# A change to a kernel

A Trainium2 kernel in raw Bass. Each change is traced through the code before it is run; then its result is given, and at the end why.

## The inputs

From the reference program:

~~~python
D_MODEL = 1024
BATCH = 1
SEQ = 512
DEPTH = 2
D_MIX = D_MODEL
HEAD_DIM = 64
H_FOX = 6
FOX_W = H_FOX * HEAD_DIM
CONV_GROUPS = 4
CONV_W = CONV_GROUPS * HEAD_DIM
CONV_K = 3
H_MLA = 6
Q_LORA = 256
KV_LORA = 256
QK_NOPE = 64
QK_ROPE = 32
V_DIM = 64
MLA_W = H_MLA * V_DIM
N_OUT_HEADS = D_MIX // HEAD_DIM
IN_W = 3 * FOX_W + H_FOX + 3 * CONV_W + Q_LORA + KV_LORA + QK_ROPE
ROPE_THETA = 10000.0
Q_BLOCK = 128
D_FF = 2816
N_EXPERTS = 8
TOP_K = 2
D_EXPERT = 3584
MOE_BLOCK = 128
N_DENSE = (DEPTH + 1) // 2
N_MOE = DEPTH // 2
ALPHA = (2 * DEPTH) ** 0.25
BETA = (8 * DEPTH) ** -0.25
LN_EPS = 1e-5
RMS_EPS = 1e-6
kernel_name = 'hybrid_fox_conv_mla_deepnorm_moe'
_drawn_inputs = setup_inputs
def setup_inputs(seed: int = 0) -> dict:
    key = jax.random.key(seed)
    ks = jax.random.split(key, 24)
    def nrm(k, shape, scale):
        return jax.random.normal(k, shape, jnp.float32) * scale
    return {
        'x': nrm(ks[0], (BATCH, SEQ, D_MODEL), 1.0),
        'c': nrm(ks[1], (BATCH, D_MODEL), 1.0),
        'w_mod': nrm(ks[2], (DEPTH, D_MODEL, 6 * D_MODEL), 0.3 * D_MODEL ** -0.5),
        'b_mod': nrm(ks[3], (DEPTH, 6 * D_MODEL), 0.02),
        'w_in': nrm(ks[4], (DEPTH, D_MODEL, IN_W), D_MODEL ** -0.5),
        'b_fgate': jnp.linspace(1.0, 5.0, H_FOX, dtype=jnp.float32)[None, :] + nrm(ks[5], (DEPTH, H_FOX), 0.1),
        'w_conv': nrm(ks[6], (DEPTH, CONV_K, CONV_W), CONV_K ** -0.5),
        'q_norm_g': 1.0 + nrm(ks[7], (DEPTH, Q_LORA), 0.02),
        'kv_norm_g': 1.0 + nrm(ks[8], (DEPTH, KV_LORA), 0.02),
        'w_uq': nrm(ks[9], (DEPTH, Q_LORA, H_MLA * (QK_NOPE + QK_ROPE)), Q_LORA ** -0.5),
        'w_ukv': nrm(ks[10], (DEPTH, KV_LORA, H_MLA * (QK_NOPE + V_DIM)), KV_LORA ** -0.5),
        'head_norm_g': 1.0 + nrm(ks[11], (DEPTH, D_MIX), 0.02),
        'w_o': nrm(ks[12], (DEPTH, D_MIX, D_MODEL), BETA * D_MIX ** -0.5),
        'ln1_g': 1.0 + nrm(ks[13], (DEPTH, D_MODEL), 0.02),
        'ln1_b': nrm(ks[14], (DEPTH, D_MODEL), 0.02),
        'ln2_g': 1.0 + nrm(ks[15], (DEPTH, D_MODEL), 0.02),
        'ln2_b': nrm(ks[16], (DEPTH, D_MODEL), 0.02),
        'ffn_w_gate': nrm(ks[17], (N_DENSE, D_MODEL, D_FF), D_MODEL ** -0.5),
        'ffn_w_up': nrm(ks[18], (N_DENSE, D_MODEL, D_FF), D_MODEL ** -0.5),
        'ffn_w_down': nrm(ks[19], (N_DENSE, D_FF, D_MODEL), BETA * D_FF ** -0.5),
        'router_w': nrm(ks[20], (N_MOE, D_MODEL, N_EXPERTS), D_MODEL ** -0.5),
        'exp_w_gate': nrm(ks[21], (N_MOE, N_EXPERTS, D_MODEL, D_EXPERT), D_MODEL ** -0.5),
        'exp_w_up': nrm(ks[22], (N_MOE, N_EXPERTS, D_MODEL, D_EXPERT), D_MODEL ** -0.5),
        'exp_w_down': nrm(ks[23], (N_MOE, N_EXPERTS, D_EXPERT, D_MODEL), BETA * D_EXPERT ** -0.5),
    }
def setup_inputs(seed=0):
    import zlib
    import numpy as np
    out = dict(_drawn_inputs(seed))
    spreads = {}
    factors = {'q_norm_g': 8.0, 'kv_norm_g': 5.372, 'head_norm_g': 4.138}
    for name, (base, spread) in spreads.items():
        noise = np.random.default_rng([zlib.crc32(name.encode()), seed]).standard_normal(out[name].shape)
        drawn = base * np.exp(spread * noise) if base else spread * noise
        out[name] = jnp.asarray(drawn.astype(out[name].dtype))
    for name, factor in factors.items():
        out[name] = (out[name] * factor).astype(out[name].dtype)
    return out
~~~

## The kernel

This version passes the check below. Parts that the changes do not touch are left out, as marked.

~~~python
import concourse.bass as bass
from concourse import mybir
from contextlib import ExitStack
P = 128
T, D = 512, 1024
TC, DC = T // P, D // P
NL = 2
HEADS, HD = 6, 64
KQ_MLA = 96
ROPE = 32
IN_W = 2470
FF, FE, NE = 2816, 3584, 8
# ... lines 13 to 16 left out
ZF, ZB, ZC, ZH, ZQ, ZK, ZR_ = 0, 6, 262, 518, 774, 1030, 1286
ZW = IN_W - Z0
C_ID, C_ONE, C_TRI, C_STRI, C_MASK, C_COS, C_SIN, C_IOTA, C_REV, C_ROW, C_EPS = (
    0, 128, 256, 384, 512, 640, 704, 768, 1280, 1288, 1296)
C_W = 1300
RING = 6
UNIT = 1024
PER_LAYER = 20 + 4 + 8
FFN_G, EXP_G = FF // 256, FE // 256
# ... lines 26 to 30 left out
def program(nc, a, out, ybuf):
# ... lines 32 to 34 left out
    MUL, ADD, SUB, MAX, MIN = ALU.mult, ALU.add, ALU.subtract, ALU.max, ALU.min
    ctx = ExitStack()
    with ctx:
        start = (nc.sbuf_base + 31) // 32 * 32
        used = [start]
        def at(name, shape, dt, offset=None):
            size = 4
            for n in shape[1:]:
                size *= n
            if offset is None:
                offset = used[0]
                used[0] += (size + 31) // 32 * 32
            return nc.alloc_sbuf_tensor_at(name, shape, dt, offset=offset)
        sems = {}
        def sem(name):
            if name not in sems:
                sems[name] = ctx.enter_context(nc.semaphore(name))
            return sems[name]
        X = at("X", [P, TC, D], fp32)
        XL = at("XL", [P, TC, D], f32r, start)
        HTH = at("HTH", [P, DC, T], f32r)
        hth_at = start + 16384
        HTL = at("HTL", [P, DC, T], f32r)
        htl_at = hth_at + 16384
        RAW = [at(f"RAW{i}", [P, UNIT], fp32) for i in range(RING)]
        WH = [at(f"WH{i}", [P, UNIT], f32r) for i in range(RING)]
        WL = [at(f"WL{i}", [P, UNIT], f32r) for i in range(RING)]
        CST = at("CST", [P, C_W], fp32)
# ... lines 63 to 69 left out
        CACT = at("CACT", [P, DC], fp32)
        VCOL = at("VCOL", [P, 24], fp32)
        MODC = at("MODC", [P, 2 * NL * 2, DC], fp32)
        BF = at("BF", [P, NL, HEADS], fp32)
        sel_at = used[0]
        FG = at("FG", [P, 4, TC * HEADS], fp32)
# ... lines 76 to 86 left out
        RW = at("RW", [P, DC, NE], fp32)
# ... lines 88 to 96 left out
        QA = at("QA", [P, HEADS, TC, KQ_MLA], fp32)
        KA = at("KA", [P, HEADS, TC, KQ_MLA], fp32)
        VA = at("VA", [P, HEADS, TC, HD], fp32)
        zr_at = used[0]
        ZR = at("ZR", [P, TC, ZW], fp32)
        oa_at = used[0]
        OA = at("OA", [P, TC, 16, HD], fp32)
        assert used[0] <= nc.sbuf_usable_end, (used[0], nc.sbuf_usable_end)
# ... lines 105 to 112 stand in the diff
        SK = [at(f"SK{i}", [P, TC, KQ_MLA], fp32, zr_at + 3072 * i + 1536) for i in range(2)]
        PR = [at(f"PR{i}", [P, T], fp32, zr_at + 6144 + 2048 * i) for i in range(2)]
        PTS = [at(f"PTS{i}", [P, T], fp32, zr_at + 10240 + 2048 * i) for i in range(2)]
        RTMP = at("RTMP", [P, 4, HEADS * TC * 16], fp32, zr_at + 14336)
        WCV = at("WCV", [P, 3, 256], fp32, oa_at + 8192)
        OSQ = at("OSQ", [P, TC, D], fp32, arena)
# ... lines 119 to 122 left out
        LT = [at(f"LT{i}", [P, D], fp32, arena + 16384 + 4096 * i) for i in range(2)]
        LNR = at("LNR", [P, 2, D], fp32, arena + 24576)
        YT = at("YT", [P, TC, D], fp32, arena + 28672)
        XH = at("XH", [P, TC, D], f32r, arena + 45056)
        YG = [[at(f"YG{i}{j}", [P, D], fp32, arena + 8192 * i + 4096 * j) for j in range(2)] for i in range(2)]
        assert arena + 45056 + 16384 <= nc.sbuf_usable_end
        PS = ctx.enter_context(nc.psum_tensor("PS", [P, 8, 512], fp32))
        w_in = a["w_in"].rearrange("l (k p) n -> l p k n", p=P)
        w_mod = a["w_mod"].rearrange("l (k p) n -> l p k n", p=P)
# ... lines 132 to 134 left out
        x_d = a["x"].rearrange("b (i p) d -> p (b i) d", p=P)
# ... lines 136 to 140 left out
        raw_ready = [sem(f"raw_ready{i}") for i in range(RING)]
        rounded, split, unit_used = sem("rounded"), sem("split"), sem("unit_used")
        def load(eng, c, d6, src, k, n):
            if c >= RING:
                eng.wait_ge(split, c - RING + 1 + RING * d6)
            dst = RAW[c % RING][:, 0:k * n].rearrange("p (k n) -> p k n", k=k)
            eng.dma_start(dst, src).then_inc(raw_ready[c % RING], 16)
        def round_unit(eng, c, d6, n=UNIT):
            s = c % RING
            eng.wait_ge(raw_ready[s], 16 * (c // RING + 1 + d6))
            if c >= RING:
                eng.wait_ge(unit_used, c - RING + 1 + RING * d6)
            eng.copy(WH[s][:, 0:n], RAW[s][:, 0:n]).then_inc(rounded, 1)
        def rest_unit(eng, c, d6, n=UNIT):
            s = c % RING
            eng.wait_ge(rounded, c + 1 + RING * d6)
            eng.tensor_tensor(WL[s][:, 0:n], RAW[s][:, 0:n], WH[s][:, 0:n].bitcast(fp32), SUB).then_inc(split, 1)
# ... lines 158 to 164 left out
        te_t, te_a, te_h, te_l = sem("te_transposed"), sem("te_scaled"), sem("te_rounded"), sem("te_split")
        TE = {}
# ... lines 167 to 170 left out
        def te_scale(eng, m, md, bank, n, scale, bias=0.0):
            eng.wait_ge(te_t, m + 1 + md)
            if m >= 2:
                eng.wait_ge(te_l, m - 1 + md)
            eng.activation(TMP[:, m % 2, 0:n], PS[:, bank, 0:n], ACT.Identity, bias=bias, scale=scale).then_inc(te_a, 1)
        def te_split(eng, m, md, k, n):
# ... lines 177 to 179 left out
            eng.tensor_tensor(HTL[:, k, 0:n], TMP[:, m % 2, 0:n], HTH[:, k, 0:n].bitcast(fp32), SUB).then_inc(te_l, 1)
        def te_transposes(eng, m, bank, srcs):
            for i, s in enumerate(srcs):
                ins = eng.transpose(PS[:, bank, i * P:(i + 1) * P], s, ident)
            ins.then_inc(te_t, 1)
        sel_done, gathered, xg_a, xg_v = (sem(s) for s in ("selected", "rows_gathered", "rows_out_act", "rows_out_dve"))
        def block_select(eng, e, j, first=False):
# ... lines 187 to 200 left out
        def block_rows(eng, e, j, bank, h):
            eng.wait_ge(gathered, 4 * e + j + 1)
            eng.wait_ge(te_t, TE_X + 2 * (4 * e + j))
            dst, src = XG[:, h * 512:(h + 1) * 512], PS[:, bank + h, :]
            (eng.copy(dst, src) if h == 0 else eng.tensor_copy(dst, src)).then_inc(xg_v if h else xg_a, 1)
        def block_turn(eng, e, j, bank):
            for h, done in enumerate((xg_a, xg_v)):
# ... lines 208 to 210 left out
                ins.then_inc(te_t, 1)
        def block_scale(eng, e, j, bank):
            for h in range(2):
                m = TE_X + 2 * (4 * e + j) + h
                eng.wait_ge(te_t, m + 1)
                eng.wait_ge(te_l, m - 1)
                for k in range(4):
                    ins = eng.activation(TMP[:, h, k * P:(k + 1) * P], PS[:, bank + h, k * P:(k + 1) * P], ACT.Identity,
                                         bias=shift_col(1, 1, 4 * h + k), scale=scale_col(1, 1, 4 * h + k))
                ins.then_inc(te_a, 1)
        def block_split(eng, e, j):
            for h in range(2):
# ... lines 223 to 228 left out
                eng.tensor_tensor(lo, t, hi.bitcast(fp32), SUB).then_inc(te_l, 1)
        def no_blocks(eng, e, blocks, *counts):
            if blocks < 4:
                for s, base, k in counts:
# ... lines 233 to 264 stand in the diff
            if q % 3 == 2:
                for h in range(2):
                    ins = eng.matmul(PS[:, bank + h, :], ones, MACC[q % 2][:, h * 512:(h + 1) * 512],
                                     start=True, stop=True)
            else:
                for j in range(DC):
                    ins = eng.matmul(PS[:, bank, j:j + 1], MACC[q % 2][:, j * P:(j + 1) * P], ones[:, 0:1],
                                     start=True, stop=True)
            ins.then_inc(mod_red, 1)
        def mod_take(eng, q, bank):
            l, s = divmod(q, 6)
            eng.wait_ge(mod_red, q + 1)
            if s % 3 == 2:
                ins = eng.tensor_scalar(GB[:, s // 3, :], PS[:, bank:bank + 2, :], 1.0, None, ADD)
            else:
                ins = eng.tensor_scalar(MODC[:, 4 * l + 2 * (s // 3) + s % 3, :], PS[:, bank, 0:DC],
                                        float(s % 3), None, ADD)
            ins.then_inc(mod_out, 1)
        def shift_col(l, j, k):
# ... lines 284 to 290 stand in the diff
        ssq, rstd_s, rstd, cn_done, kr_done = (sem(s) for s in ("ct_squares", "ct_sqrt", "ct_rstd", "ct_norm", "k_rope"))
        conv_done, wcv_load, uc, shifted, pool_step = (sem(s) for s in ("conv", "wconv_load", "conv_u", "conv_shifted", "pool_step"))
        up_out, rope_done = sem("up_out"), sem("roped")
        ones_set = sem("ones_set")
        A = {s: sem("att_" + s) for s in ("staged", "tq", "tk", "qev", "kev", "score", "mask", "max", "exp", "tp", "pev", "pv", "rd", "oev")}
        osq, on_sum, on_sqrt, on_rd, on_done = (sem("on_" + s) for s in ("sq", "sum", "sqrt", "rd", "done"))
        ln_v, ln_s, ln_n, ln_x, lnr_load = (sem("ln_" + s) for s in ("var", "sqrt", "norm", "x", "rows"))
# ... lines 298 to 300 left out
        def ATT(l, g):
            return HEADS * (2 * l + g)
        def stage_head(eng, hb, h, p, K, wait):
            if wait:
                eng.wait_ge(A["tk"], hb - 1)
            eng.tensor_copy(SQ[p][:, :, 0:K], QA[:, ds(h, 1), :, 0:K])
            eng.tensor_copy(SK[p][:, :, 0:K], KA[:, ds(h, 1), :, 0:K]).then_inc(A["staged"], 1)
        def att_tq(eng, hb, p, K, first=False):
# ... lines 309 to 319 left out
        def att_score(eng, hb, i, p, K, first=False):
# ... lines 321 to 326 left out
        def att_tp(eng, hb, i, wait=True):
# ... lines 328 to 342 left out
        def att_pe(eng, l, g):
# ... lines 344 to 364 left out
            if g == 0:
                eng.wait_ge(gate_q, 2 * (l + 1))
                eng.wait_ge(te_l, TE["c", l] + 4)
# ... lines 368 to 378 left out
        def att_act(eng, l, g):
            K, b = (HD + 2, KQ_MLA)[g], ATT(l, g)
# ... lines 381 to 383 left out
            def exp(hb, i, p, wait=True):
# ... lines 385 to 388 left out
                eng.activation(PR[i % 2][:, 0:n], PS[:, i, 0:n], ACT.Exp, bias=NM[:, p, i:i + 1],
# ... lines 390 to 396 left out
            def head(hb, p, last=False, first=False):
# ... lines 398 to 401 left out
                if not last:
                    qev(hb + 1, 1 - p)
                exp(hb, 2, p)
                pev(hb, 1, w)
# ... lines 406 to 413 stand in the diff
                head(b + 1 + 2 * it, 1)
                head(b + 2 + 2 * it, 0)
            head(b + 5, 1, last=True)
        def att_dve(eng, l, g):
            K, b = (HD + 2, KQ_MLA)[g], ATT(l, g)
# ... lines 419 to 421 left out
            def soft(hb, i, p):
                eng.wait_ge(A["score"], 4 * hb + i + 1)
                diag = PS[:, i, i * P:(i + 1) * P]
                eng.tensor_tensor(diag, diag, CST[:, C_MASK:C_MASK + P], ADD).then_inc(A["mask"], 1)
                eng.wait_ge(A["mask"], 4 * hb + i + 1)
                eng.tensor_reduce(NM[:, p, i:i + 1], PS[:, i, 0:(i + 1) * P], AX.X, MAX, negate=True).then_inc(A["max"], 1)
            def take(hb, h, p):
# ... lines 429 to 431 left out
                o = PS[:, 7, p * 256:(p + 1) * 256].rearrange("p (i d) -> p i d", d=HD)
                eng.tensor_tensor(OA[:, :, ds(h + HEADS * g, 1), :], o, RD[:, p, :].unsqueeze(2).to_broadcast([P, TC, HD]),
                                  MUL).then_inc(A["oev"], 1)
# ... lines 435 to 450 left out
        def att_pool(eng, l, g):
            K, b = (HD + 2, KQ_MLA)[g], ATT(l, g)
            if g == 0:
                eng.wait_ge(z_out, 20 * (l + 1))
                eng.wait_ge(gate_q, 2 * (l + 1))
# ... lines 456 to 464 left out
        def ln_dve(eng, n, src, ready, dst_last=None):
            def tail(i):
# ... lines 467 to 470 left out
                eng.tensor_tensor(X[:, i, :], X[:, i, :], LNR[:, 0, :], MUL).then_inc(ln_aff, 1)
                eng.wait_ge(ln_aff, m + 1)
                eng.tensor_tensor(X[:, i, :], X[:, i, :], LNR[:, 1, :], ADD).then_inc(ln_x, 1)
            for i in range(TC):
# ... lines 475 to 479 left out
                eng.tensor_tensor(t[:, :].rearrange("p (a b) -> p a b", a=2), src(i),
                                  GB[:, n % 2, :].rearrange("p (a b) -> p a b", a=2), MUL).then_inc(ln_bn, 1)
                eng.wait_ge(ln_bn, 5 * m + 1)
                eng.scalar_tensor_tensor(out=X[:, i, :], in0=X[:, i, :], scalar=ALPHA, in1=t[:, :],
                                         op0=MUL, op1=ADD).then_inc(ln_bn, 1)
                eng.wait_ge(ln_bn, 5 * m + 2)
                for h in range(2):
                    eng.bn_stats(BNS[:, i % 2, 6 * h:6 * h + 6], X[:, i, h * 512:(h + 1) * 512]).then_inc(ln_bn, 1)
# ... lines 488 to 495 left out
                eng.scalar_tensor_tensor(out=LNS[:, i % 2, 1:2], in0=MV[:, i % 2, 0:1], scalar=-1.0,
                                         in1=LNS[:, i % 2, 0:1], op0=MUL, op1=MUL).then_inc(ln_v, 1)
# ... lines 498 to 500 left out
        def ln_act(eng, n):
            for i in range(TC):
                m = 4 * n + i
                eng.wait_ge(ln_bn, 5 * m + 5)
                eng.activation(LNS[:, i % 2, 0:1], MV[:, i % 2, 1:2], ACT.Sqrt, bias=CST[:, C_EPS:C_EPS + 1]).then_inc(ln_s, 1)
# ... lines 506 to 508 left out
        def ln_rows(eng, n):
            l, w = divmod(n, 2)
            if w == 0:
                eng.wait_ge(A["oev"], ATT(l, 1) + HEADS)
# ... lines 513 to 516 left out
            for j, name in enumerate((f"ln{w + 1}_g", f"ln{w + 1}_b")):
                eng.dma_start(LNR[:, j, :], a[name][l:l + 1, :].to_broadcast([P, D])).then_inc(lnr_load, 16)
        silu_done, hm_done, hh_done, hl_done = (sem(s) for s in ("silu", "h_product", "h_rounded", "h_split"))
# ... lines 520 to 535 left out
        def swi_pe(eng, sw, N, next_block=lambda sw: None):
            small = N <= 256
            xh, xl = HTH, HTL
            def gate_up(g, units, first):
                for w in range(2):
                    for half in range(2):
                        c, d = units(2 * w + half)
                        if half == 0 and not first:
                            eng.wait_ge(hm_done if w else silu_done, sw.gb + g)
# ... lines 545 to 590 left out
        def swi_act(eng, sw, N, next_block=lambda sw: None):
            def rounded_h(g):
                eng.wait_ge(hm_done, sw.gb + g + 1)
# ... lines 594 to 623 left out
        def swi_dve(eng, sw, N, next_select=lambda sw: None, next_block=lambda sw: None):
            small = N <= 256
            def product(g):
                eng.wait_ge(silu_done, sw.gb + g + 1)
                up = PS[:, 2:4, 0:N]
                eng.tensor_tensor(SIL[:, :, 0:N], SIL[:, :, 0:N], up, MUL).then_inc(hm_done, 1)
            def low_h(g):
                eng.wait_ge(hh_done, sw.gb + g + 1)
                eng.tensor_tensor(HAL[:, :, 0:N], SIL[:, :, 0:N], HAH[:, :, 0:N].bitcast(fp32), SUB).then_inc(hl_done, 1)
            def take_down(g, units):
                for dc in range(DC):
                    eng.wait_ge(dpart, DC * (sw.gb + g) + dc + 1)
                    eng.tensor_tensor(ACC[:, dc, 0:N], ACC[:, dc, 0:N], PS[:, 4 + dc % 4, 0:N], ADD).then_inc(dtaken, 1)
# ... lines 637 to 676 left out
        def narrow_pe(eng, sw):
            def gate_up(g, units, w, first):
                for half in range(2):
                    c, d = units(2 * w + half)
                    if half == 0 and not first:
                        eng.wait_ge(hm_done if w else silu_done, sw.gb + g)
# ... lines 683 to 690 left out
            def turn(g):
                eng.wait_ge(hm_done, sw.gb + g + 1)
# ... lines 693 to 754 left out
        def narrow_dve(eng, sw):
            def product(g, up):
                eng.wait_ge(silu_done, sw.gb + g + 1)
                eng.wait_ge(unit_used, up)
                eng.tensor_tensor(SIL[:, 0, 0:256], SIL[:, 0, 0:256], PS[:, 2, 0:256], MUL).then_inc(hm_done, 1)
            def low_h(g):
                eng.wait_ge(hh_done, sw.gb + g + 1)
                eng.tensor_tensor(HAL[:, :, 0:P], PS[:, 1, 0:256].rearrange("p (f n) -> p f n", n=P),
                                  HAH[:, :, 0:P].bitcast(fp32), SUB).then_inc(hl_done, 1)
# ... lines 764 to 787 left out
        def swi_load(eng, kind, sw):
            up, dn = up_w[kind], dn_w[kind]
            e = sw.e
            def gu(units, g):
                for w in range(2):
                    for half in range(2):
                        load(eng, *units(2 * w + half), up[w][:, ds(e * DC + 4 * half, 4), ds(g * 256, 256)], 4, 256)
            def dn_(units, g):
                for fc in range(2):
                    load(eng, *units(4 + fc), dn[:, ds(e * 2 * sw.G + 2 * g + fc, 1), :], 1, D)
# ... lines 798 to 802 left out
        def by_width(eng, count, body, widths=WIDTHS):
# ... lines 804 to 812 left out
        def units_ahead(eng, e, part):
            with eng.If(e < NE - 1):
                for j in range(AHEAD):
                    part(eng, SWI_BASE[1] + j, EXP_G * (e + 1))
        def expert(eng, engine_body):
            with eng.Fori(0, NE) as e:
                count = eng.value_load(CNT[0:1, ds(e, 1)], min_val=0, max_val=T)
                sw = Swi(SWI_BASE[1], EXP_G, FFN_G, 1, e, AHEAD)
                by_width(eng, count, lambda N: engine_body(sw, e, N))
# ... lines 822 to 842 stand in the diff
                for half in range(2):
                    for u in range(4):
                        if l == 0 and half == 1 and u == 2:
                            sp.wait_ge(zero_done, 1)
                            for q in range(4):
                                rows = ybuf.rearrange("(q p r) d -> q p (r d)", q=4, p=P)[q].rearrange("p (r d) -> p r d", d=512)
                                sp.dma_start(rows, ZERO[:, :].bitcast(fp32).unsqueeze(1).to_broadcast([P, 16, 512])
                                             ).then_inc(y_st, 16)
                        load(sp, b + 24 + 4 * half + u, 0, w_o[l, :, O_CHUNKS[u], half * 512:(half + 1) * 512], 2, 512)
                if l == 0:
                    swi_load(sp, 0, Swi(SWI_BASE[0], FFN_G, 0, 0))
                else:
                    with sp.Fori(0, NE) as e:
                        swi_load(sp, 1, Swi(SWI_BASE[1], EXP_G, FFN_G, 1, e))
            for i in range(TC):
                sp.wait_ge(ln_x, 12 + i + 1)
                sp.dma_start(out_d[:, i, :], X[:, i, :]).then_inc(sem("out_stored"), 16)
            sp.wait_ge(sem("out_stored"), 16 * TC)
        @block.gpsimd
        def _(pool):
            step = [0]
            def link(ins):
                step[0] += 1
                ins.then_inc(pool_step, 1)
                pool.wait_ge(pool_step, step[0])
            mod_load(pool, 0)
            mod_load(pool, 1)
            for l in range(NL):
                if l:
                    pool.wait_ge(ln_x, 8)
                pool.memset(QA[:, :, :, HD + 1:HD + 2], 1.0)
# ... lines 874 to 884 stand in the diff
                pool.memset(U1[0:1, 0, :], 0.0)
                pool.memset(U2[0:2, 0, :], 0.0)
                link(pool.tensor_tensor(ZCc, ZCc, Zh, MUL))
                for s, U in ((1, U1), (2, U2)):
                    pool.dma_start(U[s:112 + s, :, :], ZR[0:112, :, ZC:ZC + 256]).then_inc(shifted, 16)
                    pool.dma_start(U[112 + s:P, :, :], ZR[112:P - s, :, ZC:ZC + 256]).then_inc(shifted, 16)
                    pool.dma_start(U[0:s, 1:TC, :], ZR[P - s:P, 0:TC - 1, ZC:ZC + 256]).then_inc(shifted, 16)
                oc = OA[:, :, 12:16, :].rearrange("p i h d -> p i (h d)")
# ... lines 893 to 899 stand in the diff
                link(pool.tensor_tensor(U2[:, :, :], U2[:, :, :], tap(0), MUL))
                link(pool.tensor_tensor(Zh, Zh, U1[:, :, :], ADD))
                link(pool.tensor_tensor(Zh, Zh, U2[:, :, :], ADD))
                pool.tensor_tensor(oc, Zh, Zb, MUL).then_inc(conv_done, 1)
                pool.wait_ge(conv_done, l + 1)
                att_pool(pool, l, 0)
# ... lines 906 to 911 stand in the diff
            for i in range(TC):
                if i >= 2:
                    pool.wait_ge(ln_bn, 5 * (12 + i - 2) + 1)
                else:
# ... lines 916 to 921 left out
        def _(act):
            act.wait_ge(vrow_t, 1)
            act.activation(CACT[:, :], PS[:, 0, 0:DC], ACT.Silu).then_inc(y_out, 4)
            act.copy(VCOL[:, :], PS[:, 0, DC:32]).then_inc(vcol, 1)
            for l in range(NL):
# ... lines 927 to 931 left out
                act.wait_ge(mod_out, 2 if l == 0 else 8)
                for k in range(DC):
                    te_scale(act, TE["h1", l] + k, 0, k, T, scale_col(l, 0, k), shift_col(l, 0, k))
                def z_take(c):
                    for i in range(TC):
# ... lines 937 to 939 left out
                        def heads(s, lo, hi):
                            return s[:, lo:hi].rearrange("p (h d) -> p h d", d=HD)
                        if c == 0:
                            act.activation(QA[:, :, i, 0:HD], heads(src, 0, 384), ACT.Copy, scale=HD ** -0.5)
                            ins = act.copy(KA[:, 0:2, i, 0:HD], heads(src, 384, 512))
                        elif c == 1:
                            act.copy(KA[:, 2:6, i, 0:HD], heads(src, 0, 256))
                            ins = act.copy(VA[:, 0:4, i, :], heads(src, 256, 512))
                        elif c == 2:
                            act.copy(VA[:, 4:6, i, :], heads(src, 0, 128))
                            ins = act.copy(ZR[:, i, 0:384], src[:, 128:512])
                        else:
                            n = win_cols(c)
                            ins = act.copy(ZR[:, i, 384 + 512 * (c - 3):384 + 512 * (c - 3) + n], src[:, 0:n])
                        ins.then_inc(z_out, 1)
                for c in range(5):
                    for u in range(4):
                        if l == 0 or c:
# ... lines 958 to 968 stand in the diff
                                             ACT.Square, accum_out=SS[:, 0, 2 * i + w:2 * i + w + 1])
                ins.then_inc(ssq, 1)
                act.wait_ge(ssq, l + 1)
                act.activation(SS[:, 0, 0:8], SS[:, 0, 0:8], ACT.Sqrt, bias=CST[:, C_EPS + 1:C_EPS + 2],
                               scale=1.0 / 256).then_inc(rstd_s, 1)
                for k in range(4):
                    g = VCOL[:, (0, 4)[k // 2] + 2 * l + k % 2:(0, 4)[k // 2] + 2 * l + k % 2 + 1]
                    te_scale(act, TE["c", l] + k, 0, 4 + k, T, g)
# ... lines 977 to 979 left out
                for j in range(4):
                    for i in range(TC):
                        act.wait_ge(unit_used, b + 20 + j + 1)
                        src = PS[:, j % 2 * 4 + i, :]
                        if j == 0:
                            act.wait_ge(A["staged"], ATT(l, 1))
                            ins = act.activation(QA[:, 0:5, i, :], src[:, 0:480].rearrange("p (h d) -> p h d", d=96),
                                                 ACT.Copy, scale=KQ_MLA ** -0.5)
                        elif j == 1:
                            ins = act.activation(QA[:, 5, i, :], src[:, 0:96], ACT.Copy, scale=KQ_MLA ** -0.5)
                        else:
                            h0, h1 = (0, 4) if j == 2 else (4, 6)
                            s = src[:, 0:P * (h1 - h0)].rearrange("p (h d) -> p h d", d=P)
                            act.copy(KA[:, h0:h1, i, 0:HD], s[:, :, 0:HD])
                            ins = act.copy(VA[:, h0:h1, i, :], s[:, :, HD:P])
# ... lines 995 to 998 left out
                act.wait_ge(A["oev"], ATT(l, 1) + HEADS)
                act.wait_ge(conv_done, l + 1)
# ... lines 1001 to 1003 left out
                act.activation(SS[:, 1, :], SS[:, 1, :], ACT.Sqrt, bias=CST[:, C_EPS + 1:C_EPS + 2],
                               scale=1.0 / HD).then_inc(on_sqrt, 1)
# ... lines 1006 to 1018 left out
            act.activation(RWH[:, :, :], RW[:, :, :], ACT.Copy).then_inc(sem("router_rounded"), 1)
            act.wait_ge(sem("route_diff"), 1)
            act.activation(RT1[:, 5, :], RT1[:, 4, :], ACT.Exp).then_inc(sem("route_exp"), 1)
# ... lines 1022 to 1056 left out
        def _(dv):
            def link(ins):
                steps["dve"] += 1
                ins.then_inc(dve, 1)
                dv.wait_ge(dve, steps["dve"])
# ... lines 1062 to 1064 left out
            mod_sum(dv, 0)
            mod_sum(dv, 1)
            mod_take(dv, 0, 4)
            mod_take(dv, 1, 6)
            for l in range(NL):
                b = BASE[l]
# ... lines 1071 to 1076 stand in the diff
                for c in range(5):
                    for u in range(4):
                        if l == 0 or c:
                            rest_unit(dv, b + 4 * c + u, 0, 2 * win_cols(c))
                    for q in MOD_WHEN[l, c]:
# ... lines 1082 to 1095 stand in the diff
                kt = [RTK[:, j, :].rearrange("p (i d) -> p i d", d=16) for j in range(4)]
                dv.tensor_tensor(kt[0], x1, cos, MUL)
                dv.tensor_tensor(kt[1], x2, sin, MUL)
                dv.tensor_tensor(kt[2], x2, cos, MUL)
                link(dv.tensor_tensor(kt[3], x1, sin, MUL))
                dv.tensor_tensor(KRO[:, :, 0:16], kt[0], kt[1], SUB)
                dv.tensor_tensor(KRO[:, :, 16:32], kt[2], kt[3], ADD).then_inc(kr_done, 1)
                dv.wait_ge(rstd_s, l + 1)
                link(dv.reciprocal(SS[:, 0, 0:8], SS[:, 0, 0:8]))
                cn = CN[:, :, :].rearrange("p i (w c) -> p i w c", w=2)
# ... lines 1106 to 1115 stand in the diff
                    rest_unit(dv, b + 20 + j, 0, 2 * UP_COLS[j])
                att_dve(dv, l, 0)
                dv.wait_ge(up_out, 16 * l + 8)
                q1, q2 = QA[:, :, :, 64:80], QA[:, :, :, 80:96]
                cb, sb_ = (z.unsqueeze(1).to_broadcast([P, HEADS, TC, 16]) for z in (cos, sin))
                rt = [RTMP[:, j, :].rearrange("p (h i d) -> p h i d", h=HEADS, d=16) for j in range(4)]
                dv.tensor_tensor(rt[0], q1, cb, MUL)
                dv.tensor_tensor(rt[1], q2, sb_, MUL)
                dv.tensor_tensor(rt[2], q2, cb, MUL)
                link(dv.tensor_tensor(rt[3], q1, sb_, MUL))
                dv.tensor_tensor(q1, rt[0], rt[1], SUB).then_inc(rope_done, 1)
                dv.tensor_tensor(q2, rt[2], rt[3], ADD).then_inc(rope_done, 1)
                dv.wait_ge(A["staged"], ATT(l, 1))
                dv.tensor_copy(KA[:, :, :, 64:96], KRO[:, :, :].unsqueeze(1).to_broadcast([P, HEADS, TC, ROPE])).then_inc(rope_done, 1)
# ... lines 1130 to 1132 left out
                for i in range(TC):
                    dv.wait_ge(osq, 4 * l + i + 1)
                    dv.tensor_reduce(SS[:, 1, 16 * i:16 * i + 16], OSQ[:, i, :].rearrange("p (h d) -> p h d", d=HD),
                                     AX.X, ADD).then_inc(on_sum, 1)
# ... lines 1137 to 1139 left out
                for i in range(TC):
                    dv.tensor_tensor(OA[:, i, :, :], OA[:, i, :, :],
                                     SS[:, 1, 16 * i:16 * i + 16].unsqueeze(2).to_broadcast([P, 16, HD]), MUL).then_inc(on_done, 1)
                for k in range(DC):
                    te_split(dv, TE["o", l] + k, 0, k, T)
# ... lines 1145 to 1147 left out
                for k in range(DC):
                    te_split(dv, TE["h2", l] + k, 0, k, T)
# ... lines 1150 to 1155 left out
            dv.tensor_tensor(RWL[:, :, :], RW[:, :, :], RWH[:, :, :].bitcast(fp32), SUB).then_inc(sem("router_split"), 1)
# ... lines 1157 to 1173 left out
            dv.tensor_tensor(v1[4], v1[1], v1[0], SUB).then_inc(sem("route_diff"), 1)
            dv.tensor_tensor(RT8[:, 5, :], RT8[:, 3, :], RT8[:, 4, :], ADD).then_inc(sem("chosen"), 1)
# ... lines 1176 to 1223 left out
            link(dv.tensor_tensor(X[:, :, :], XH[:, :, :].bitcast(fp32), XL[:, :, :].bitcast(fp32), ADD))
            def ready(i):
                dv.wait_ge(sem(f"y_back{i % 2}"), 32 * (i // 2 + 1))
                y0, y1 = YG[i % 2]
                link(dv.tensor_scalar(y0[:, :], y0[:, :], RT1[:, 6, i:i + 1], None, MUL))
                link(dv.scalar_tensor_tensor(out=y0[:, :], in0=y1[:, :], scalar=RT1[:, 7, i:i + 1], in1=y0[:, :],
                                             op0=MUL, op1=ADD))
# ... lines 1231 to 1246 stand in the diff
                        ins.then_inc(sem("ffn_t"), 1)
                    pe.wait_ge(ln_x, 8)
                for k in range(DC):
                    te_transposes(pe, TE["h1", l] + k, k, [X[:, i, k * P:(k + 1) * P] for i in range(TC)])
                pe.wait_ge(te_l, TE["h1", l] + 8)
                for c in range(5):
                    n = win_cols(c)
                    for u in range(4):
                        pe.wait_ge(split, b + 4 * c + u + 1)
                        s = (b + 4 * c + u) % RING
                        for i in range(TC):
                            if u == 0 and c >= 2:
                                pe.wait_ge(z_out, 20 * l + 4 * (c - 2) + i + 1)
                            if u == 0 and i == 2 and c:
                                pe.wait_ge(mod_out, MOD_WHEN[l, c - 1][-1] + 1)
# ... lines 1262 to 1264 left out
                                    ins = pe.matmul(PS[:, c % 2 * 4 + i, 0:n], ht[:, k, i * P:(i + 1) * P],
                                                    wt[s][:, kk * n:(kk + 1) * n],
                                                    start=(k == 0 and j == 0), stop=(k == DC - 1 and j == 2))
                        ins.then_inc(unit_used, 1)
                    for j, q in enumerate(MOD_WHEN[l, c]):
# ... lines 1270 to 1286 stand in the diff
                pe.wait_ge(A["oev"], ATT(l, 1))
                for j in range(4):
                    n = UP_COLS[j]
                    s = (b + 20 + j) % RING
# ... lines 1291 to 1302 left out
                pe.wait_ge(A["oev"], ATT(l, 1) + HEADS)
                pe.wait_ge(on_done, 4 * (l + 1))
                for k in range(DC):
                    te_transposes(pe, TE["o", l] + k, k,
                                  [OA[:, i, 2 * k:2 * k + 2, :].rearrange("p h d -> p (h d)") for i in range(TC)])
                pe.wait_ge(te_l, TE["o", l] + 8)
                for half in range(2):
                    for u in range(4):
                        n = b + 24 + 4 * half + u
                        pe.wait_ge(split, n + 1)
                        for i in range(TC):
                            for kk in range(2):
                                k = 2 * u + kk
                                for j, (ht, wt) in enumerate(((HTH, WH), (HTH, WL), (HTL, WH))):
                                    ins = pe.matmul(PS[:, 4 * half + i, :], ht[:, k, i * P:(i + 1) * P],
                                                    wt[n % RING][:, kk * 512:(kk + 1) * 512],
# ... lines 1319 to 1323 left out
                pe.wait_ge(te_l, TE["h2", l] + 8)
# ... lines 1325 to 1344 left out
            def next_block(sw):
                pe.wait_ge(hm_done, sw.gb + sw.G)
# ... lines 1347 to 1397 left out
def kernel(**inputs):
# ... lines 1399 to 1409 left out
    ybuf = nc.dram_tensor("expert_rows", (NE * T, D), mb.dt.float32, kind="Internal").ap()
    program(nc, aps, out, ybuf)
    return run(nc, [arrays], core_ids=[0]).results[0]["out"]
~~~

## The check

Each version is built for the chip and then run in the instruction-level simulator with its race detector on. The run must end, and the outputs must be finite and agree with the reference within bounds. A version can fail by a data race, a semaphore race, a deadlock, NaN or inf, wrong values, a read of memory that it has not written, or a refusal by the build. The simulator fills memory that was never written with NaN and refuses most reads of bytes that still belong to an earlier tile.

## Change 1, to the kernel above

~~~diff
--- before.py
+++ after.py
@@ -105,8 +105,8 @@
         MACC = [at(f"MACC{i}", [P, D], fp32, oa_at + 4096 * i) for i in range(2)]
         MODW = [at(f"MODW{i}", [P, D], fp32, oa_at + 4096 * (2 + i)) for i in range(2)]
         CN = at("CN", [P, TC, 512], fp32, htl_at + 8192)
-        U1 = at("U1", [P, TC, 256], fp32, hth_at + 8192)
-        U2 = at("U2", [P, TC, 256], fp32, hth_at + 12288)
+        U1 = at("U1", [P, TC, 256], fp32, oa_at)
+        U2 = at("U2", [P, TC, 256], fp32, oa_at + 4096)
         QT = [at(f"QT{i}", [P, T], fp32, hth_at + 8192 + 2048 * i) for i in range(2)]
         KT = [at(f"KT{i}", [P, T], fp32, hth_at + 12288 + 2048 * i) for i in range(2)]
         SQ = [at(f"SQ{i}", [P, TC, KQ_MLA], fp32, zr_at + 3072 * i) for i in range(2)]
@@ -233,32 +233,56 @@
                     eng.wait_ge(s, base + k * (4 * e + blocks))
                     eng.sem_inc(s, k * (4 - blocks))
         modw_ready = [sem("modw_ready0"), sem("modw_ready1")]
+        mod_first = [sem(f"mod_first{i}") for i in range(RING)]
+        modw_scaled = sem("modw_scaled")
         modw_used, macc_init, macc_zero = sem("modw_used"), sem("macc_init"), sem("macc_zero")
         mod_red, mod_out = sem("mod_reduced"), sem("mod_out")
-        MOD_WHEN = {(0, 0): [2], (0, 1): [3], (0, 2): [4], (0, 3): [5], (0, 4): [6, 7],
+        MOD_WHEN = {(0, 0): [2], (0, 1): [3], (0, 2): [4], (0, 3): [5], (0, 4): [],
                     (1, 0): [8], (1, 1): [9], (1, 2): [10], (1, 3): [11], (1, 4): []}
         def mod_bank(c, j):
             return ((c + 1) % 2) * 4 + (2 if c < 4 else j * 2)
-        def mod_load(eng, q):
+        def mod_load(eng, q, part=None):
             l, s = divmod(q, 6)
             if q >= 2:
                 eng.wait_ge(mod_red, q - 1)
             eng.memset(MACC[q % 2][:, :], 0.0).then_inc(macc_zero, 1)
             eng.wait_ge(macc_zero, q + 1)
             eng.dma_start(MACC[q % 2][0:1, :], a["b_mod"][l:l + 1, s * D:(s + 1) * D]).then_inc(macc_init, 16)
-            for k in range(DC):
+            for k in range(DC if q >= 2 else 0):
                 m = 8 * q + k
-                if m >= 2:
-                    eng.wait_ge(modw_used, m - 1)
+                eng.wait_ge(modw_used, m - 1)
                 eng.dma_start(MODW[m % 2][:, :], w_mod[l, :, k, s * D:(s + 1) * D]).then_inc(modw_ready[m % 2], 16)
+                if part and k:
+                    part(k - 1)
+            if part:
+                part(DC - 1)
+        def mod_load_first(eng, m):
+            if m >= RING:
+                eng.wait_ge(modw_used, m - RING + 1)
+            q, k = divmod(m, DC)
+            eng.dma_start(RAW[m % RING][:, :], w_mod[0, :, k, q * D:(q + 1) * D]).then_inc(mod_first[m % RING], 16)
+        def mod_sum_pool(eng, q, k):
+            if k == 0:
+                eng.wait_ge(macc_init, 16 * (q + 1))
+            m = 8 * q + k
+            w = MODW[m % 2][:, :]
+            eng.wait_ge(modw_ready[m % 2], 16 * (m // 2 - 7))
+            eng.tensor_tensor(w, w, CACT[:, k:k + 1].to_broadcast([P, D]), MUL).then_inc(modw_scaled, 1)
+            eng.wait_ge(modw_scaled, m - 47)
+            eng.wait_ge(modw_used, m)
+            eng.tensor_tensor(MACC[q % 2][:, :], MACC[q % 2][:, :], w, ADD).then_inc(modw_used, 1)
         def mod_sum(eng, q):
             eng.wait_ge(macc_init, 16 * (q + 1))
             for k in range(DC):
                 m = 8 * q + k
-                eng.wait_ge(modw_ready[m % 2], 16 * (m // 2 + 1))
+                if q < 2:
+                    eng.wait_ge(mod_first[m % RING], 16 * (m // RING + 1))
+                else:
+                    eng.wait_ge(modw_ready[m % 2], 16 * (m // 2 - 7))
+                rows = RAW[m % RING] if q < 2 else MODW[m % 2]
                 if m:
                     eng.wait_ge(modw_used, m)
-                eng.scalar_tensor_tensor(out=MACC[q % 2][:, :], in0=MODW[m % 2][:, :], scalar=CACT[:, k:k + 1],
+                eng.scalar_tensor_tensor(out=MACC[q % 2][:, :], in0=rows[:, :], scalar=CACT[:, k:k + 1],
                                          in1=MACC[q % 2][:, :], op0=MUL, op1=ADD).then_inc(modw_used, 1)
         def mod_reduce(eng, q, bank):
             eng.wait_ge(modw_used, 8 * (q + 1))
@@ -284,7 +308,7 @@
             return MODC[:, 4 * l + 2 * j, k:k + 1]
         def scale_col(l, j, k):
             return MODC[:, 4 * l + 2 * j + 1, k:k + 1]
-        loads = sem("first_loads")
+        loads, x_load = sem("first_loads"), sem("x_load")
         vrow_t, vcol = sem("vrow_transposed"), sem("vcol")
         z_out = sem("z_out")
         gate_n, gate_l, gate_f, gate_s, gate_q = (sem("gate_" + s) for s in ("neg", "log", "f", "sum", "q"))
@@ -406,8 +430,6 @@
                 exp(hb, 3, p)
                 pev(hb, 2)
                 pev(hb, 3)
-            if g == 0:
-                eng.wait_ge(conv_done, l + 1)
             qev(b, 0)
             head(b, 0, first=True)
             with eng.Fori(0, 2) as it:
@@ -822,21 +844,28 @@
         block = ctx.enter_context(nc.Block())
         @block.sync
         def _(sp):
-            sp.dma_start(CST[:, :], a["consts"]).then_inc(loads, 16)
             sp.dma_start(VROW[0:8, :], a["c"].rearrange("b (k p) -> (b k) p", p=P)).then_inc(loads, 16)
             sp.dma_start(VROW[8:12, :], a["q_norm_g"].rearrange("l (k p) -> (l k) p", p=P)).then_inc(loads, 16)
             sp.dma_start(VROW[12:16, :], a["kv_norm_g"].rearrange("l (k p) -> (l k) p", p=P)).then_inc(loads, 16)
             sp.dma_start(VROW[16:32, :], a["head_norm_g"].rearrange("l (k p) -> (l k) p", p=P)).then_inc(loads, 16)
-            sp.dma_start(X[:, :, :], x_d).then_inc(loads, 16)
+            sp.dma_start(CST[:, :], a["consts"]).then_inc(loads, 16)
+            for m in range(2 * DC):
+                mod_load_first(sp, m)
+            sp.dma_start(X[:, :, :], x_d).then_inc(x_load, 16)
             for l in range(NL):
-                sp.dma_start(BF[:, l, :], a["b_fgate"][l:l + 1, :].to_broadcast([P, HEADS])).then_inc(loads, 16)
-            sp.dma_start(RW[:, :, :], a["router_w"][0].rearrange("(k p) e -> p k e", p=P)).then_inc(loads, 16)
-            sp.wait_ge(modw_used, 12)
+                sp.dma_start(BF[:, l, :], a["b_fgate"][l:l + 1, :].to_broadcast([P, HEADS])).then_inc(x_load, 16)
+            sp.dma_start(RW[:, :, :], a["router_w"][0].rearrange("(k p) e -> p k e", p=P)).then_inc(x_load, 16)
+            for s in range(RING):
+                m = max(m for m in range(2 * DC) if m % RING == s)
+                sp.wait_ge(modw_used, m + 1)
+                load(sp, s, 0, w_in[0, :, 2 * (s % 4):2 * (s % 4) + 2, 512 * (s // 4):512 * (s // 4) + 512], 2, 512)
             for l in range(NL):
                 b = BASE[l]
                 for c in range(5):
                     n = win_cols(c)
                     for u in range(4):
+                        if b + 4 * c + u < RING:
+                            continue
                         load(sp, b + 4 * c + u, 0, w_in[l, :, 2 * u:2 * u + 2, 512 * c:512 * c + n], 2, n)
                 for j, (w, o) in enumerate(((w_uq, 0), (w_uq, 480), (w_ukv, 0), (w_ukv, 512))):
                     load(sp, b + 20 + j, 0, w[l, :, :, o:o + UP_COLS[j]], 2, UP_COLS[j])
@@ -874,11 +903,9 @@
                 pool.memset(KA[:, :, :, HD:HD + 1], 1.0).then_inc(ones_set, 1)
                 for c in range(5):
                     for q in MOD_WHEN[l, c]:
-                        if l == 1:
-                            pool.wait_ge(te_t, TE["o", 0] + 8)
                         mod_load(pool, q)
-                pool.wait_ge(z_out, 20 * (l + 1))
-                pool.wait_ge(modw_used, 8 * (8 if l == 0 else 12))
+                pool.wait_ge(z_out, 20 * l + 16)
+                pool.wait_ge(mod_red, 6 if l == 0 else 12)
                 pool.dma_start(WCV[:, :, :], a["w_conv"][l:l + 1, :, :].rearrange("l k c -> l (k c)").to_broadcast([P, 768])
                                .rearrange("p (k c) -> p k c", k=3)).then_inc(wcv_load, 16)
                 ZCc, Zh, Zb = ZR[:, :, ZC:ZC + 256], ZR[:, :, ZH:ZH + 256], ZR[:, :, ZB:ZB + 256]
@@ -893,7 +920,6 @@
                 def tap(k):
                     return WCV[:, k:k + 1, :].to_broadcast([P, TC, 256])
                 pool.wait_ge(wcv_load, 16 * (l + 1))
-                pool.wait_ge(mod_red, 8 if l == 0 else 12)
                 link(pool.tensor_tensor(Zh, ZCc, tap(2), MUL))
                 pool.wait_ge(shifted, 96 * (l + 1))
                 pool.tensor_tensor(U1[:, :, :], U1[:, :, :], tap(1), MUL)
@@ -906,6 +932,9 @@
                 att_pool(pool, l, 1)
                 ln_rows(pool, 2 * l)
                 if l == 0:
+                    pool.wait_ge(te_t, TE["o", 0] + 8)
+                    for q in (6, 7):
+                        mod_load(pool, q, lambda k: mod_sum_pool(pool, q, k))
                     ln_rows(pool, 1)
             ln_rows(pool, 3)
             pool.wait_ge(routed, 2)
@@ -958,11 +987,12 @@
                             round_unit(act, b + 4 * c + u, 0, 2 * win_cols(c))
                     if c:
                         z_take(c - 1)
+                    if c == 4:
+                        act.wait_ge(gate_n, l + 1)
+                        act.activation(FG[:, 2, :], FG[:, 1, :], ACT.Exp).then_inc(gate_l, 1)
+                        act.wait_ge(gate_l, 2 * l + 1)
+                        act.activation(FG[:, 2, :], FG[:, 2, :], ACT.Ln, bias=1.0).then_inc(gate_l, 1)
                 z_take(4)
-                act.wait_ge(gate_n, l + 1)
-                act.activation(FG[:, 2, :], FG[:, 1, :], ACT.Exp).then_inc(gate_l, 1)
-                act.wait_ge(gate_l, 2 * l + 1)
-                act.activation(FG[:, 2, :], FG[:, 2, :], ACT.Ln, bias=1.0).then_inc(gate_l, 1)
                 for i in range(TC):
                     for w in range(2):
                         ins = act.activation(CN[:, i, w * 256:(w + 1) * 256], ZR[:, i, ZQ + w * 256:ZQ + (w + 1) * 256],
@@ -1071,6 +1101,8 @@
                 if l:
                     for n in range(4):
                         rest_unit(dv, b + n, 0)
+                    mod_take(dv, 6, 2)
+                    mod_take(dv, 7, 3)
                     ln_dve(dv, 1, lambda i: PS[:, 2 * i:2 * i + 2, :], lambda i: dv.wait_ge(sem("ffn_t"), i + 1))
                 for k in range(DC):
                     te_split(dv, TE["h1", l] + k, 0, k, T)
@@ -1082,14 +1114,20 @@
                         mod_sum(dv, q)
                     for j, q in enumerate(MOD_WHEN[l, c]):
                         mod_take(dv, q, mod_bank(c, j))
+                    if c == 4:
+                        dv.wait_ge(z_out, 20 * l + 12)
+                        fg = [FG[:, j, :].rearrange("p (i h) -> p i h", h=HEADS) for j in range(4)]
+                        link(dv.tensor_tensor(fg[0], ZR[:, :, ZF:ZF + HEADS], BF[:, l:l + 1, :].to_broadcast([P, TC, HEADS]), ADD))
+                        link(dv.tensor_scalar(FG[:, 1, :], FG[:, 0, :], -1.0, None, MUL))
+                        dv.tensor_tensor(FG[:, 1, :], FG[:, 0, :], FG[:, 1, :], MIN).then_inc(gate_n, 1)
+                        dv.wait_ge(gate_l, 2 * (l + 1))
+                        dv.scalar_tensor_tensor(out=FG[:, 3, :], in0=FG[:, 0, :], scalar=0.0, in1=FG[:, 2, :],
+                                                op0=MIN, op1=SUB).then_inc(gate_f, 1)
+                dv.wait_ge(gate_s, l + 1)
+                f = PS[:, 4, 0:TC * HEADS].rearrange("p (i h) -> p h i", h=HEADS)
+                dv.tensor_scalar(QA[:, :, :, HD], f, 1.0, None, MUL).then_inc(gate_q, 1)
+                dv.tensor_scalar(KA[:, :, :, HD + 1], f, -1.0, None, MUL).then_inc(gate_q, 1)
                 dv.wait_ge(z_out, 20 * (l + 1))
-                fg = [FG[:, j, :].rearrange("p (i h) -> p i h", h=HEADS) for j in range(4)]
-                link(dv.tensor_tensor(fg[0], ZR[:, :, ZF:ZF + HEADS], BF[:, l:l + 1, :].to_broadcast([P, TC, HEADS]), ADD))
-                link(dv.tensor_scalar(FG[:, 1, :], FG[:, 0, :], -1.0, None, MUL))
-                dv.tensor_tensor(FG[:, 1, :], FG[:, 0, :], FG[:, 1, :], MIN).then_inc(gate_n, 1)
-                dv.wait_ge(gate_l, 2 * (l + 1))
-                dv.scalar_tensor_tensor(out=FG[:, 3, :], in0=FG[:, 0, :], scalar=0.0, in1=FG[:, 2, :],
-                                        op0=MIN, op1=SUB).then_inc(gate_f, 1)
                 cos, sin = (CST[:, o:o + 64].rearrange("p (i d) -> p i d", d=16) for o in (C_COS, C_SIN))
                 x1, x2 = ZR[:, :, ZR_:ZR_ + 16], ZR[:, :, ZR_ + 16:ZR_ + 32]
                 r = [RT8[:, j, :].rearrange("p (i d) -> p i d", d=8) for j in range(8)]
@@ -1106,10 +1144,6 @@
                 dv.tensor_tensor(cn, ZR[:, :, ZQ:ZQ + 512].rearrange("p i (w c) -> p i w c", w=2),
                                  SS[:, 0, 0:8].rearrange("p (i w) -> p i w", w=2).unsqueeze(3).to_broadcast([P, TC, 2, 256]),
                                  MUL).then_inc(kr_done, 1)
-                dv.wait_ge(gate_s, l + 1)
-                f = PS[:, 0, 0:TC * HEADS].rearrange("p (i h) -> p h i", h=HEADS)
-                dv.tensor_scalar(QA[:, :, :, HD], f, 1.0, None, MUL).then_inc(gate_q, 1)
-                dv.tensor_scalar(KA[:, :, :, HD + 1], f, -1.0, None, MUL).then_inc(gate_q, 1)
                 for k in range(4):
                     te_split(dv, TE["c", l] + k, 0, k, T)
                 for j in range(4):
@@ -1231,16 +1265,22 @@
             ln_dve(dv, 3, lambda i: YG[i % 2][0][:, :].rearrange("p (a b) -> p a b", a=2), ready)
         @block.tensor
         def _(pe):
-            pe.wait_ge(loads, 16 * 9)
+            pe.wait_ge(loads, 16 * 5)
             pe.transpose(PS[:, 0, 0:32], VROW[:, :], CST[0:32, C_ID:C_ID + 32]).then_inc(vrow_t, 1)
             mod_reduce(pe, 0, 4)
             mod_reduce(pe, 1, 6)
             pe.wait_ge(mod_out, 2)
+            pe.wait_ge(x_load, 16 * 4)
             for l in range(NL):
                 b = BASE[l]
                 if l:
+                    pe.wait_ge(hm_done, FFN_G)
+                    mod_reduce(pe, 6, 2)
+                    mod_reduce(pe, 7, 3)
                     pe.wait_ge(acc_done, 1)
                     for i in range(TC):
+                        if i == 1:
+                            pe.wait_ge(mod_out, 8)
                         for k in range(DC):
                             ins = pe.transpose(PS[:, 2 * i + k // 4, k % 4 * P:(k % 4 + 1) * P],
                                                ACC[:, k, i * P:(i + 1) * P], ident)
@@ -1270,17 +1310,18 @@
                         if c:
                             pe.wait_ge(z_out, 20 * l + 4 * c)
                         mod_reduce(pe, q, mod_bank(c, j))
-                pe.wait_ge(z_out, 20 * (l + 1))
-                if l == 0:
-                    pe.wait_ge(mod_out, 8)
+                pe.wait_ge(z_out, 20 * l + 16)
+                pe.wait_ge(mod_out, 6 if l == 0 else 12)
                 pe.wait_ge(gate_f, l + 1)
                 for i in range(TC):
                     for j in range(i + 1):
                         w = CST[:, C_TRI:C_TRI + P] if j == i else ones
-                        ins = pe.matmul(PS[:, 0, i * HEADS:(i + 1) * HEADS], w, FG[:, 3, j * HEADS:(j + 1) * HEADS],
+                        ins = pe.matmul(PS[:, 4, i * HEADS:(i + 1) * HEADS], w, FG[:, 3, j * HEADS:(j + 1) * HEADS],
                                         start=(j == 0), stop=(j == i))
                 ins.then_inc(gate_s, 1)
                 pe.wait_ge(kr_done, 2 * (l + 1))
+                pe.wait_ge(gate_q, 2 * (l + 1))
+                pe.wait_ge(z_out, 20 * (l + 1))
                 for k in range(4):
                     te_transposes(pe, TE["c", l] + k, 4 + k, [CN[:, i, k * P:(k + 1) * P] for i in range(TC)])
                 att_pe(pe, l, 0)
~~~

### Trace

1. Hunks in order.
- U1/U2 move from HTH's upper half to `oa_at` and `oa_at + 4096`, the bytes of MACC0/MACC1 and of OA rows i=0,1.
- q=0,1 modulation weights go to RAW slots through `mod_load_first` on sync, with `mod_first[i]`. `mod_load` skips its k loop for q<2.
- q=6,7 are loaded and summed on Pool (`mod_sum_pool`, `modw_scaled`) after layer 0's attention.
- `att_act` loses its `conv_done` wait.
- Sync: first loads are split into `loads` (5) and `x_load` (4), and the first six w_in units are hoisted.
- Pool: conv waits become `z_out` 20l+16 and `mod_red` 6/12.
- ACT and DVE: the gate arithmetic moves into c==4, and `gate_q` moves ahead of the k-rope and CN work.
- PE: gate sums move to bank 4, and `mod_reduce` 6,7 moves to the head of layer 1, in banks 2 and 3.

2. RAW reuse. For m=0..5 there is no wait. For m=6, `modw_used >= 1` frees slot 0. For m=15, `>= 10` frees slot 3. DVE waits `mod_first[m % RING] >= 16*(m//RING+1)`: m=0 needs 16, m=6 needs 32, m=15 (slot 3) needs 48. Each slot has one DMA in flight, because the next issue follows the consuming increment. The hoisted w_in loads wait for the last m of each slot (12, 13, 14, 15, 10, 11) plus 1. Their source columns, `512*(s//4)`, and rows, `2*(s%4)`, match units 0..5. This part is sound.

3. MACC initialisation for q=0,1. Which increments meet `macc_init >= 16`? Pool runs `mod_load(pool, 0)`: memset, wait `macc_zero >= 1`, DMA of b_mod into MACC0 with `macc_init` +16. The loop is now `range(DC if q >= 2 else 0)`, empty. `mod_load(pool, 1)` follows: memset, wait `macc_zero >= 2`, DMA into MACC1, again `macc_init` +16. Nothing waits for the first DMA in between. Before the change, the k loop of q=0 waited on `modw_used`, which rises only after DVE has passed `macc_init >= 16`, so the DMAs never overlapped.

4. DVE in `mod_sum(dv, 0)` does `eng.wait_ge(macc_init, 16 * (q + 1))`, value 16, then reads and writes MACC0. Two DMAs on this one semaphore can now be in flight, with a total of 32. The Trainium skill's DMA page says a DMA's 16 comes from engines that finish independently, and that with two DMAs sharing a semaphore an intermediate wait can pass before the first has landed. It also says that one issuing queue does not make completions FIFO. Could another wait cover it? `mod_first[0]` comes from sync's weight DMA and says nothing of Pool's. For q=0 nothing printed closes this. Value 32 for q=1 is the full total and is sound. For q>=2, the k=2 load waits `modw_used >= 8q+1`, so one initialisation is in flight there.

5. Pool sums. m=48: `modw_ready0` needs 16*17, and slot 0 has had m=16,18,...,48, which is 17 loads. `modw_scaled` needs 1. The load at k=2 waits 49, supplied by part(0), issued after the k=1 load. q=7, k=0 waits 55, supplied by earlier parts. m=63: `modw_scaled` 16. No cycle. Both operands are fp32 SBUF, legal on GpSimd. OA is free, since `te_t >= TE["o", 0] + 8` precedes them. MACC0 needs `mod_red >= 5` and MACC1 needs 6, both met by q=4 and q=5.

6. U1/U2 and OA. The conv memsets follow `mod_red` 6 or 12, so PE has read MACC. WCV covers MODW0, used up by then. `oc` overlaps the tail of U1 and U2, but both were read by linked operations before. Can an attention `take` write OA earlier? Pool issues `att_pool` after its `conv_done` wait; `staged` is counted six heads per group. If all staging is on Pool, every head follows conv. The staging calls lie in left-out lines, so this rests on the count `staged >= ATT(l, 1)`.

7. ZR against staging. `gate_q` formerly followed DVE's CN read of ZR; now it precedes the read. ZW is 1318 if Z0 is 1152, so row 0 of ZQ lies at bytes 3096..5144, and slot 1 of SQ/SK lies at 3072..6144. Head 1's staging could write there before DVE's CN multiply or ACT's squares read it. `stage_head` waits only for `tk >= hb - 1`, which the earlier group meets, and Pool's printed waits are `z_out` and `gate_q`. Lines 456 to 464 are left out and could hold a `kr_done` wait, so this is a possible data race, not an established one.

8. Gate movement. ZF arrives with chunk 2, `z_out` 12. ACT gives `gate_l` after z_take(3), which needs only the c=3 matmuls, whose splits are already issued. PE uses bank 4 after `z_out` 16, when chunk 3 is drained. The `te_transposes` into bank 4 wait `gate_q`. `mod_out` 6 covers q=5. No cycle and no bank clash.

9. Layer 1 head. PE waits `hm_done >= 11`, so banks 2 and 3 are read out; the reduces fill them, DVE takes them, and the i==1 transposes wait `mod_out` 8. DVE's preceding rest_units need ACT and sync, and from PE only `unit_used` counts that it raises before its `hm_done` wait. `mod_sum` 8 on DVE waits `modw_used >= 64`, Pool's last increment, so the two incrementing engines are ordered.

10. Weighing. Step 4 holds on every schedule and occurs at the very start: a wait for 16 on a semaphore that two unordered DMAs both raise. Step 7 comes later and hangs on unseen lines. The same flaw as step 4 could also be named as a race on MACC0, but its cause is the ambiguous wait. A pass would require the checker to treat same-queue DMA completions as ordered. The forecast is a semaphore race on `macc_init`.

Verdict before the run: it fails with a semaphore race (chance of passing: 30 in 100).

### Result

The version failed with a semaphore race.

~~~text
SemaphoreRace: DVE (I-4559) waits for semaphore $127 macc_init >= 16, which can be met by Pool (I-525) (incremented it to 16) and also by Pool (I-528) (incremented it to 32): on hardware the wait may pass after either.
~~~

## Trying a fix

Steps 3 and 4 found it: I-4559 is DVE's wait for 16 on `macc_init` ($127), and I-525 and I-528 are Pool's unordered `b_mod` DMAs. Pool must see the earlier initialisation complete before issuing the next; waiting in `mod_load` keeps one semaphore.

~~~diff
--- before.py
+++ after.py
@@ -248,4 +248,6 @@
             eng.memset(MACC[q % 2][:, :], 0.0).then_inc(macc_zero, 1)
             eng.wait_ge(macc_zero, q + 1)
+            if q:
+                eng.wait_ge(macc_init, 16 * q)
             eng.dma_start(MACC[q % 2][0:1, :], a["b_mod"][l:l + 1, s * D:(s + 1) * D]).then_inc(macc_init, 16)
             for k in range(DC if q >= 2 else 0):
~~~

The second DMA is now issued after Pool has seen 16, so its increment is ordered after those that DVE's wait counted. For later q the count `16 * q` has already been reached, and the first DMA depends on nothing behind the new wait, so no deadlock follows. The main risk is step 7: head 1's staging may overwrite ZR before the CN multiply reads it, unless left-out lines guard it. Chance of passing: 62 in 100.

The patched version failed with a data race.

~~~text
RaceCondition: Single-core race (core 0)
READ(ZR_103) without proper synchronization with prior op WRITE(ZR_103) which is Activation instruction #61, but this READ is only synchronized with Activation instructions through #59.
Prior Instruction I-1238 : ACT TensorCopy wait:S[unit_used]>=20 out=[dt.float32@ZR_103_set+896:[[5272, 128], [1, 422]]] in=[dt.float32@PS_set:[[4096, 128], [1, 422]]]  update:S[z_out]++1
Current Instruction I-1245 : ACT Activation out=[dt.float32@CN_109_set:[[2048, 128], [1, 256]], dt.float32@SS_81_set:[[128, 128], [1, 1]]] in=[dt.float32@ZR_103_set+774:[[5272, 128], [1, 256]], 0, 1, 0] func=ActivationFunctionType.Square 
~~~

### A second try, on top of the first

The `macc_init` fault is gone, and a second one that it hid now shows. ACT's copy I-1238, from `z_take(4)`, writes 422 columns of ZR from 896; ACT's Square I-1245 reads 256 from 774, so columns 896 to 1029 overlap with no wait between. Formerly `gate_n` stood between them, raised by DVE after `z_out >= 20 * (l + 1)`. The change moved that gate block ahead of `z_take(4)`. ACT must itself wait for the full `z_out` count. The same move took ZR's order from `gate_q`: it no longer follows DVE's CN multiply, so Pool's staging into SQ/SK likely overwrites ZR too early, as step 7 suspected; the left-out lines may guard it. A `kr_done` wait in `att_pool` restores that order.

~~~diff
--- before.py
+++ after.py
@@ -477,4 +477,5 @@
             if g == 0:
                 eng.wait_ge(z_out, 20 * (l + 1))
+                eng.wait_ge(kr_done, 2 * (l + 1))
                 eng.wait_ge(gate_q, 2 * (l + 1))
                 eng.wait_ge(kr_done, 2 * (l + 1))
@@ -996,4 +997,5 @@
                         act.activation(FG[:, 2, :], FG[:, 2, :], ACT.Ln, bias=1.0).then_inc(gate_l, 1)
                 z_take(4)
+                act.wait_ge(z_out, 20 * (l + 1))
                 for i in range(TC):
                     for w in range(2):
~~~

Chunk 4's four copies bring `z_out` to `20 * (l + 1)` before the Squares, so each ZR write is seen. `kr_done` reaches `2 * (l + 1)` after the CN multiply, which follows ACT's squares through `rstd_s`; none of these needs Pool's convolution or staging, so the new waits close no cycle. A further order lost with the moved gate, or a fault in layer 1's deferred modulation, could still be hidden. Chance of passing: 72 in 100.

The patched version passed the check.

The run confirms the waits together; no chip ran the patched version. The `macc_init` and ACT waits cure the faults shown. The `kr_done` wait, a guess at left-out lines, adds no order: the context lines of its own patch show that `att_pool` already made the same wait right after `gate_q`. So the second try's "A `kr_done` wait in `att_pool` restores that order" is false: Pool's staging in `att_pool` had not lost it. Given up is the overlap of successive initialisations. In the first forecast, "For later q the count `16 * q` has already been reached" is false at q=2: `mod_red >= 1` does not imply 32.

## Why change 1 failed

An intermediate count on a semaphore that two DMAs in flight share may be met before the first has landed; the Trainium skill's DMA page says so. Before the change, q=0's weight loop waited on `modw_used`, which rises only after DVE has passed its wait for 16, so the second DMA was not issued early.

A chip could compute wrong values. DVE could start accumulating in MACC0 before the bias row lands, losing the bias or overwriting part of the sum. No chip run shows this.

The second fault has its own rule: program order on one engine does not make its read of its own earlier write safe; a wait for the write's completion does. The message applies it to ACT, and the Trainium skill's VectorE page says that AWS's compiler treats a same-engine read-after-write as needing a semaphore.

The trace in hindsight. Steps 3 and 4 decided the first failure, by the right cause. Step 4 is false in "Value 32 for q=1 is the full total and is sound": q=2's DMA waits only for `mod_red >= 1`, so it may be in flight with q=1's, and the total can reach 48. "one initialisation is in flight there" fails for q=2 likewise. The wait on `16 * q` in the patched version closes this pair too.

Step 8 missed the second fault: it followed the moved gate's counts and banks, but not the order that `gate_n` had given ACT's squares.

Step 7 was left open on left-out lines; the `kr_done` wait in the second try's context lines answers it for staging on Pool. No run reported a race there. Step 6 also rested on unseen staging calls.

To carry over. When a loop between two DMAs on one counting semaphore is emptied or moved, check, for every successive pair, that the second DMA's increments still come after the consumer's wait or after the first DMA's full count; do the same for a moved wait that also covered an engine's later read of its own output.
